# A change to a kernel

A Trainium2 kernel in raw Bass. Each change is traced through the code before it is run; then its result is given, and at the end why.

## The inputs

From the reference program:

~~~python
D_MODEL = 1024
BATCH = 1
SEQ = 1024
DEPTH = 1
SSM_WIDTH = D_MODEL // 2
SSM_GROUP = 16
SSM_GROUPS = SSM_WIDTH // SSM_GROUP
SSM_STATE = 64
N_HEADS = 8
HEAD_DIM = 64
ATTN_WIDTH = N_HEADS * HEAD_DIM
KV_DIM = HEAD_DIM
IDX_HEADS = 4
IDX_DIM = 64
INDEX_TOPK = 256
Q_BLOCK = 128
N_BRANCH = 2
D_FF = -(-8 * D_MODEL // (3 * 256)) * 256
RMS_EPS = 1e-6
DT_MIN = 1e-3
DT_MAX = 1e-1
IN_SIZES = (SSM_WIDTH, ATTN_WIDTH, KV_DIM, KV_DIM, IDX_HEADS * IDX_DIM, IDX_DIM, IDX_HEADS, N_BRANCH * D_MODEL)
IN_COLS = sum(IN_SIZES)
IN_SPLITS = tuple(int(s) for s in np.cumsum(IN_SIZES)[:-1])
DEPTH_2 = 2
SSD_HEAD_DIM = 64
SSD_WIDTH = D_MODEL
SSD_HEADS = SSD_WIDTH // SSD_HEAD_DIM
SSD_GROUPS = 4
SSD_STATE = 128
SSD_CONV = 4
SSD_CHUNK = 128
SSD_CONV_CH = SSD_WIDTH + 2 * SSD_GROUPS * SSD_STATE
DA_QK_DIM = 64
DA_V_DIM = 128
DA_HEADS = D_MODEL // DA_V_DIM
DA_QK_WIDTH = DA_HEADS * 2 * DA_QK_DIM
DA_WIDTH = DA_HEADS * DA_V_DIM
REL_BUCKETS = 32
REL_MAX_DIST = 128
def setup_inputs(seed=0):
    out = dict(first_inputs(seed))
    for name, value in second_inputs(seed + 1).items():
        if name != "x":
            out[name + "_2"] = value
    return out
def setup_inputs(seed=0):
    import zlib
    import numpy as np
    out = dict(_drawn_inputs(seed))
    spreads = {}
    factors = {'norm1_g': 3.127,
     'A_re': 8.0,
     'B_re': 3.105,
     'B_im': 3.172,
     'C_re': 3.15,
     'C_im': 3.205,
     'b_glu': 8.0,
     'q_norm_g': 8.0,
     'k_norm_g': 8.0,
     'idx_k_norm_g': 6.019}
    for name, (base, spread) in spreads.items():
        noise = np.random.default_rng([zlib.crc32(name.encode()), seed]).standard_normal(out[name].shape)
        drawn = base * np.exp(spread * noise) if base else spread * noise
        out[name] = __import__('jax').numpy.asarray(drawn.astype(out[name].dtype))
    for name, factor in factors.items():
        out[name] = (out[name] * factor).astype(out[name].dtype)
    return out
~~~

## The kernel

This version passes the check below. Parts that the changes do not touch are left out, as marked.

~~~python
from contextlib import ExitStack
import numpy as np
import concourse.bass as bass
from concourse import mybir
from concourse.alu_op_type import AluOpType as ALU
F32 = mybir.dt.float32
F32R = mybir.dt.float32r
U32 = mybir.dt.uint32
ACT = mybir.ActivationFunctionType
AX = mybir.AxisListType
P = 128
L = 1024
D = 1024
TT = L // P
KD = D // P
NC = 512
EPS = 1e-6
DMA = 16
HUGE = 1e30
class Place:
# ... lines 21 to 38 left out
            def _(pool):
                for first, end in runs:
                    pool.sem_clear(range(first, end))
    def sb(self, name, shape, dt=F32):
        return self.ctx.enter_context(self.nc.sbuf_tensor(f"{self.tag}_{name}", shape, dt))
    def ps(self, name, shape, dt=F32):
        return self.ctx.enter_context(self.nc.psum_tensor(f"{self.tag}_{name}", shape, dt))
    def sem(self, name):
        sem = self.ctx.enter_context(self.nc.semaphore(f"{self.tag}_{name}"))
        self.numbers.append(sem.num)
        return sem
    def store_sem(self, name):
        return self.nc.alloc_semaphore(f"{self.tag}_{name}")
class Link:
    def __init__(self, eng, sem):
        self.eng, self.sem, self.base, self.n = eng, sem, 0, 0
# ... lines 55 to 60 left out
    def wait(self):
        self.eng.wait_ge(self.sem, self.base + self.n)
# ... lines 63 to 65 left out
    def end(self, turns):
        assert self.n == self.per, (self.n, self.per)
# ... lines 68 to 77 left out
def pairs(eng, n, body):
    if n >= 4:
        with eng.Fori(0, n // 2) as r:
# ... lines 81 to 87 left out
def make_identity(nc, ident):
    with Place(nc, "id") as pl:
        zero = pl.sem("zeroed")
        made = pl.sem("made")
        with nc.Block() as block:
            @block.gpsimd
            def _(pool):
                pool.memset(ident[:, :], 0.0).then_inc(zero, 1)
                pool.wait_ge(zero, 1)
                pool.affine_select(out=ident[:, :], in_=ident[:, :], compare_op=ALU.not_equal, fill=1.0,
                                   base=0, pattern=[[-1, P]], channel_multiplier=1).then_inc(made, 1)
# ... lines 99 to 108 stand in the diff
        ld = [pl.sem(f"x_loaded{s}") for s in range(2)]
        g_ld = pl.sem("gain_loaded")
        summed = pl.sem("squares_summed")
# ... lines 112 to 118 stand in the diff
        stored = pl.sem("lo_stored")
# ... lines 120 to 161 stand in the diff
                pool.sem_inc(stored, 2)
                def body(t, s, r):
                    pool.wait_ge(hi, t + 1)
                    pool.tensor_tensor(XT[:, 1, :, bass.ds(t * P, P)], xg[:, s, :, :],
                                       XT[:, 0, :, bass.ds(t * P, P)].bitcast(F32), ALU.subtract).then_inc(stored, 1)
                pairs(pool, TT, body)
# ... lines 168 to 180 stand in the diff
        w = pl.sb("w", [P, 2, KD, NC])
        ws = pl.sb("ws", [P, 2, 2, KD, NC], F32R)
        stage = pl.sb("stage", [P, B, NC])
# ... lines 184 to 187 left out
        out_st = pl.store_sem("out_stored")
        staged = pl.sem("stage_free")
        summed = pl.sem("group_summed")
        moved = pl.sem("group_moved")
        def each(eng, work):
            done = 0
            for seg in segments:
                width = min(NC, seg[0].shape[1])
                chunks = seg[0].shape[1] // width
                assert done % 2 == 0 and width * chunks == seg[0].shape[1]
                pairs(eng, chunks, lambda c, s, r: work(c + done, s, r + done // 2, c * width, width, seg))
                done += chunks
        with nc.Block() as block:
            @block.sync
            def _(sp):
                def body(c, s, r, col, width, seg):
                    sp.wait_ge(split, c + 1)
                    sp.dma_start(w[:, s, :, :width],
                                 seg[0].rearrange("(k p) n -> p k n", p=P)[:, :, bass.ds(col, width)]).then_inc(w_ld[s], DMA)
                each(sp, body)
            @block.vector
            def _(dve):
                dve.sem_inc(split, 2)
                def body(c, s, r, col, width, seg):
                    dve.wait_ge(w_ld[s], (r + 1) * DMA)
                    dve.wait_ge(summed, G * c + G)
# ... lines 214 to 219 left out
            def _(pe):
                pe.sem_inc(summed, 2 * G)
                def body(c, s, r, col, width, seg):
                    pe.wait_ge(split, c + 3)
                    for g in range(G):
# ... lines 225 to 232 left out
                        mm.then_inc(summed, 1)
                each(pe, body)
            @block.scalar
            def _(act):
                act.sem_inc(moved, B)
                def body(c, s, r, col, width, seg):
                    n = NC if seg[2] else width
                    for g in range(G):
                        act.wait_ge(summed, c * G + g + 1 + 2 * G)
                        act.wait_ge(staged, c * G + g + 1)
                        act.activation(stage[:, g % B, :n], acc[:, g % B, :n], seg[3]).then_inc(moved, 1)
                each(act, body)
            @block.gpsimd
            def _(pool):
                pool.sem_inc(staged, B)
                def body(c, s, r, col, width, seg):
                    n = NC if seg[2] else width
                    for g in range(G):
# ... lines 251 to 255 left out
                        pool.dma_start(dst, stage[:, g % B, :n]).then_inc(out_st, DMA)
                        pool.wait_ge(out_st, (c * G + g + 1) * DMA)
                        pool.sem_inc(staged, 1)
                each(pool, body)
def reduce_tokens(nc, tag, AT, W, res, out):
# ... lines 261 to 265 left out
    with Place(nc, tag) as pl:
# ... lines 267 to 272 left out
        ld = [pl.sem(f"item_loaded{s}") for s in range(2)]
        res_ld = pl.store_sem("residual_loaded")
# ... lines 275 to 277 left out
        summed = pl.sem("tile_summed")
        added = pl.sem("tile_added")
        out_st = pl.store_sem("out_stored")
# ... lines 281 to 299 left out
                    def body(k, i, s, before, first, last):
                        sp.wait_ge(split, i + 1)
                        sp.dma_start(a[:, s, :, :], Av[bass.ds(k, 1)].rearrange("i p k t -> (i p) k t")).then_inc(ld[s], DMA)
                        sp.dma_start(w[:, s, :, :], Wv[bass.ds(k, 1), :, :, h * NC:(h + 1) * NC].rearrange(
                            "i p k n -> (i p) k n")).then_inc(ld[s], DMA)
# ... lines 305 to 327 left out
                    def body(k, i, s, before, first, last):
                        act.wait_ge(ld[s], (before + 1) * 2 * DMA)
                        act.wait_ge(used, i + 1)
                        act.activation(sa[:, s, 0, :, :], a[:, s, :, :], ACT.Copy)
                        act.activation(sw[:, s, 0, :, :], w[:, s, :, :], ACT.Copy).then_inc(rounded, 1)
# ... lines 333 to 336 left out
                def body(k, i, s, before, first, last):
                    dve.wait_ge(rounded, i + 1)
                    dve.tensor_tensor(sa[:, s, 1, :, :], a[:, s, :, :], sa[:, s, 0, :, :].bitcast(F32), ALU.subtract)
                    dve.tensor_tensor(sw[:, s, 1, :, :], w[:, s, :, :], sw[:, s, 0, :, :].bitcast(F32),
                                      ALU.subtract).then_inc(split, 1)
# ... lines 342 to 358 left out
def swiglu_up(nc, tag, XT, Wg, Wu, hT):
    F = Wg.shape[1]
    CW = 2 * P
    chunks, G = F // CW, 4
    Wgv = Wg.rearrange("(k p) n -> p k n", p=P)
    Wuv = Wu.rearrange("(k p) n -> p k n", p=P)
    with Place(nc, tag) as pl:
# ... lines 366 to 374 left out
        summed = pl.sem("group_summed")
        silu_done = pl.sem("silu_done")
        gated = pl.sem("group_gated")
        out_st = pl.sem("out_stored")
# ... lines 379 to 381 left out
            def _(sp):
                def body(c, s, r):
                    sp.wait_ge(split, c + 1)
                    sp.dma_start(w[:, s, 0, :, :], Wgv[:, :, bass.ds(c * CW, CW)]).then_inc(w_ld[s], DMA)
                    sp.dma_start(w[:, s, 1, :, :], Wuv[:, :, bass.ds(c * CW, CW)]).then_inc(w_ld[s], DMA)
                pairs(sp, chunks, body)
# ... lines 388 to 417 left out
                def body(c, s, r):
                    for g in range(G):
                        dve.wait_ge(silu_done, c * G + g + 1)
                        dve.wait_ge(h_free, c * G + g + 1)
                        dve.tensor_tensor(h[:, g % 2, :], acc[:, g % 2, 1, :], sil[:, g % 2, :],
                                          ALU.mult).then_inc(gated, 1)
# ... lines 424 to 435 left out
def merge_branches(nc, tag, ysT, yaT, Ws, Wa, gT, mT):
    KS = 4
    G = 2 * KD
# ... lines 439 to 446 left out
        g_ld = [pl.sem(f"gates_loaded{s}") for s in range(2)]
        summed = pl.sem("group_summed")
        gated = pl.sem("group_gated")
        merged = pl.sem("group_merged")
        out_st = pl.store_sem("out_stored")
# ... lines 452 to 498 left out
def s5_branch(nc, tag, p1, prm, ident, outT):
    with Place(nc, tag) as pl:
# ... lines 501 to 673 left out
            def _(pool):
                pool.memset(MT[:, :, :], 0.0).then_inc(pl_pool, 1)
                pool.wait_ge(pl_pool, 1)
# ... lines 677 to 717 left out
            def _(sp):
                sp.wait_ge(moved, len(groups))
                for s in range(S_T):
                    sp.dma_start(MT[s * S_CH:(s + 1) * S_CH, :, s * S_CH:P],
                                 K16[:, :, 0:P - s * S_CH]).then_inc(shifted, DMA)
                sp.wait_ge(shifted, S_T * DMA)
# ... lines 724 to 735 left out
            def _(sp):
                sp.dma_start(dsk[:, :], prm["D_skip"].partition_broadcast(P)).then_inc(d_ld, DMA)
            @block.gpsimd
            def _(pool):
                pool.wait_ge(d_ld, DMA)
                pool.tensor_tensor(uc[:, :, :], uc[:, :, :], dsk[:, :].unsqueeze(1).to_broadcast([P, S_T, S_W]),
                                   ALU.mult).then_inc(skip, 1)
                pool.wait_ge(skip, 1)
# ... lines 744 to 755 left out
            def _(act):
                for n in range(8):
                    act.wait_ge(win, n + 1)
                    i = n % 4
                    act.activation(w[:, n // 4, 4 * i:4 * i + 4, :], acc[:, n, :, :], ACT.Copy).then_inc(w_mv, 1)
# ... lines 761 to 803 left out
        out_st = pl.store_sem("out_stored")
        with nc.Block() as block:
            @block.sync
            def _(sp):
                sp.dma_start(wg[:, :, :], prm["w_glu"].rearrange("(k p) n -> p k n", p=P)).then_inc(glu_ld, DMA)
                sp.dma_start(bg[:, :], prm["b_glu"].rearrange("(k p) -> p k", p=P),
                             allow_slow_non_contiguous=True).then_inc(glu_ld, DMA)
# ... lines 811 to 866 left out
            def _(pool):
                for i in range(8):
                    n, h = i // 2, i % 2
                    pool.wait_ge(gated, i + 1)
                    pool.dma_start(outT[n * P:(n + 1) * P, h * NC:(h + 1) * NC],
                                   yT[:, n, h * NC:(h + 1) * NC]).then_inc(out_st, DMA)
                pool.wait_ge(out_st, 8 * DMA)
A_H, A_D = 8, 64
# ... lines 875 to 881 left out
def sparse_prepare(nc, tag, p1, gains, F, V, wi, ident):
    R = WI0 + I_H - Q0
    NH = A_H + 2
    with Place(nc, tag) as pl:
        row = pl.sb("row", [P, 2, R])
        xs = pl.sb("xs", [P, 2, 8, P])
        sq = pl.sb("sq", [P, 2, NH, A_D])
        st = pl.sb("st", [P, 2, 4, NH])
        gc = pl.sb("gc", [P, 8])
        pT = pl.ps("pT", [P, 2, 8, P])
        ld = [pl.sem(f"rows_loaded{s}") for s in range(2)]
        g_ld = pl.sem("gains_loaded")
        ones = pl.sem("ones_ready")
        squared = pl.sem("squared")
        mean = pl.sem("mean_ready")
        root = pl.sem("root_ready")
        copied = pl.sem("raw_columns_copied")
        inv = pl.sem("inverse_ready")
        scaled = pl.sem("rows_scaled")
# ... lines 901 to 903 left out
        with nc.Block() as block:
            @block.sync
            def _(sp):
                sp.wait_ge(ones, 1)
                for c0, n, g in ((0, 4, gains[0]), (4, 1, gains[1]), (7, 1, gains[2])):
                    for q in range(2):
                        for c in range(c0, c0 + n):
                            sp.dma_start(gc[q * A_D:(q + 1) * A_D, c:c + 1], g.rearrange("(d o) -> d o", o=1),
                                         allow_slow_non_contiguous=True).then_inc(g_ld, DMA)
                def body(t, s, r):
                    sp.wait_ge(scaled, t + 1)
                    sp.dma_start(row[:, s, :], p1[bass.ds(t * P, P), Q0:Q0 + R]).then_inc(ld[s], DMA)
                pairs(sp, TT, body)
            @block.gpsimd
            def _(pool):
                pool.memset(gc[:, :], 1.0).then_inc(ones, 1)
                def body(t, s, r):
                    pool.wait_ge(ld[s], (r + 1) * DMA)
                    pool.wait_ge(mean, t + 1)
                    for q0, n, c in ((0, A_H, 0), (A_H, 1, K0 - Q0), (A_H + 1, 1, KI0 - Q0)):
                        v = row[:, s, c:c + n * A_D].rearrange("p (h d) -> p h d", d=A_D)
                        last = pool.tensor_tensor(sq[:, s, q0:q0 + n, :], v, v, ALU.mult)
                    last.then_inc(squared, 1)
                pairs(pool, TT, body)
            @block.scalar
            def _(act):
                def body(t, s, r):
                    act.wait_ge(ld[s], (r + 1) * DMA)
# ... lines 932 to 937 left out
                    act.wait_ge(mean, t + 3)
                    act.activation(st[:, s, 2, :], st[:, s, 1, :], ACT.Sqrt).then_inc(root, 1)
                pairs(act, TT, body)
            @block.vector
            def _(dve):
                dve.sem_inc(scaled, 2)
                dve.sem_inc(stored, 2)
                dve.sem_inc(mean, 2)
                dve.wait_ge(g_ld, 12 * DMA)
                link = Link(dve, chain)
                def body(t, s, r):
# ... lines 949 to 951 left out
                    link(dve.tensor_reduce(st[:, s, 0, :], sq[:, s, :, :], AX.X, ALU.add))
                    dve.tensor_scalar(st[:, s, 1, :], st[:, s, 0, :], 1.0 / A_D, EPS, ALU.mult, ALU.add).then_inc(mean, 1)
                    dve.wait_ge(root, t + 1)
                    dve.reciprocal(st[:, s, 3, :], st[:, s, 2, :]).then_inc(inv, 1)
                    dve.wait_ge(inv, t + 1)
                    dve.wait_ge(turned, t + 1)
                    dve.wait_ge(copied, t + 1)
                    for q0, n, c, o in ((0, A_H, 0, 0), (A_H, 1, K0 - Q0, 4), (A_H, 1, K0 - Q0, 4.5),
                                        (A_H + 1, 1, KI0 - Q0, 7), (A_H + 1, 1, KI0 - Q0, 7.5)):
                        dst = xs[:, s, :, :].rearrange("p a b -> p (a b)")[:, int(o * P):int(o * P) + n * A_D]
                        last = dve.tensor_tensor(dst.rearrange("p (h d) -> p h d", d=A_D),
                                                 row[:, s, c:c + n * A_D].rearrange("p (h d) -> p h d", d=A_D),
                                                 st[:, s, 3, q0:q0 + n].unsqueeze(2).to_broadcast([P, n, A_D]), ALU.mult)
                    last.then_inc(scaled, 1)
                    dve.wait_ge(turned, t + 3)
                    dve.tensor_tensor(F[:, :, bass.ds(t * P, P)], pT[:, s, :, :],
                                      gc[:, :].unsqueeze(2).to_broadcast([P, 8, P]), ALU.mult).then_inc(stored, 1)
                    if s == 1:
                        link.end(TT // 2)
                pairs(dve, TT, body)
            @block.tensor
            def _(pe):
                pe.sem_inc(turned, 2)
                def body(t, s, r):
                    pe.wait_ge(scaled, t + 3)
                    pe.wait_ge(stored, t + 1)
                    for k in range(8):
                        last = pe.transpose(pT[:, s, k, :], xs[:, s, k, :], ident[:, :])
                    last.then_inc(turned, 1)
                pairs(pe, TT, body)
def masks_and_gates(nc, tag, F, wi, M, XT, Wg, gT):
    FIRST = TOPK // P
    CW, G, B = 2 * P, 4, 4
# ... lines 985 to 992 stand in the diff
        score = pl.sb("score", [P, 2, L])
        work = pl.sb("work", [P, L])
# ... lines 995 to 1013 left out
        split = pl.sem("w_split")
        summed = pl.sem("group_summed")
# ... lines 1016 to 1029 stand in the diff
                def load(c, s):
                    sp.dma_start(w[:, s, :, :], Wv[:, :, bass.ds(c * CW, CW)]).then_inc(w_ld[s], DMA)
                def store(c):
                    for g in range(G):
                        sp.wait_ge(moved, c * G + g + 1 + B)
                        sp.sem_inc(passed_sp, 1)
                        sp.dma_start(gT[bass.ds(c * CW + (g // 2) * P, P), (g % 2) * NC:(g % 2 + 1) * NC],
                                     stage[:, g % B, :]).then_inc(out_st, DMA)
                        sp.wait_ge(out_st, (c * G + g + 1) * DMA)
# ... lines 1039 to 1042 left out
                def body(c, s, r):
                    sp.wait_ge(split, c + 1)
                    sp.sem_inc(passed_sp, 1)
                    load(c + 2, s)
                    store(c)
                pairs(sp, chunks - 2, body)
                store(chunks - 2)
                store(chunks - 1)
            @block.tensor
            def _(pe):
                pe.sem_inc(summed, 2 * G)
                def score_of(b):
# ... lines 1055 to 1064 left out
                def gates_of(c, s):
                    pe.wait_ge(split, c + 1)
                    for g in range(G):
                        m, h = g // 2, g % 2
# ... lines 1069 to 1075 stand in the diff
                def score_of(b):
                    w = (blocks[b] + 1) * P
                    for h in range(I_H):
# ... lines 1079 to 1082 left out
                                       ACT.Relu).then_inc(relu, 1)
                def gates_of(c, s):
                    for g in range(G):
# ... lines 1086 to 1092 stand in the diff
                def score_block(b):
                    qb = blocks[b]
                    w = (qb + 1) * P
# ... lines 1096 to 1107 left out
                for b, qb in enumerate(blocks):
                    w = (qb + 1) * P
                    if b + 1 < NB:
# ... lines 1111 to 1126 left out
            def _(pool):
                def split_chunk(c):
                    s = c % 2
                    pool.wait_ge(w_ld[s], (c // 2 + 1) * DMA)
                    if c >= 2:
                        pool.wait_ge(summed, G * c + G)
# ... lines 1133 to 1135 left out
                def hide(b):
                    qb = blocks[b]
                    pool.wait_ge(scored, b + 1)
                    d = score[:, b % 2, qb * P:(qb + 1) * P]
                    pool.affine_select(out=d, in_=d, compare_op=ALU.is_ge, fill=UNSEEN, base=0, pattern=[[-1, P]],
                                       channel_multiplier=1).then_inc(hid, 1)
                n = mask_at(FIRST)
                pool.memset(M[:, 0:n], 0.0).then_inc(zeroed, 1)
                pool.wait_ge(zeroed, 1)
                for qb in range(FIRST):
# ... lines 1146 to 1159 stand in the diff
    N = 2 * TT
    with Place(nc, tag) as pl:
        raw = pl.sb("raw", [P, 2, L])
# ... lines 1163 to 1187 left out
        summed = pl.sem("values_summed")
        inv = pl.sem("inverse_ready")
# ... lines 1190 to 1193 left out
        out_st = pl.store_sem("out_stored")
        with nc.Block() as block:
            @block.sync
            def _(sp):
                def body(h, s, r):
                    sp.wait_ge(x_split, h + 1)
                    sp.sem_inc(passed_sp, 1)
                    for rows in (slice(0, A_D), slice(A_D, P)):
                        for a in range(2):
                            sp.dma_start(raw[rows, a:a + 1, :], F[a * A_D:(a + 1) * A_D, bass.ds(h, 1), :]).then_inc(raw_ld, DMA)
                pairs(sp, PAIRS, body)
            @block.gpsimd
            def _(pool):
# ... lines 1207 to 1217 left out
                def body(h, s, r):
                    subtract(h, s)
                    pool.wait_ge(o_mv, (h + 1) * TT + 1)
                    pool.dma_start(yT[bass.ds(h * P, P), :], yo[:, :]).then_inc(out_st, DMA)
                    pool.wait_ge(out_st, (h + 1) * DMA)
                    pool.sem_inc(yo_free, 1)
                pairs(pool, PAIRS, body)
            @block.tensor
            def _(pe):
                pe.sem_inc(turned, 2)
                pe.sem_inc(summed, 2)
                pe.sem_inc(o_tr, 2)
                pe.wait_ge(k_split, 1)
                def body(h, s, r):
# ... lines 1232 to 1247 left out
                    def values(i):
# ... lines 1249 to 1255 left out
                        mm.then_inc(summed, 1)
                    def turn_output(qb):
                        pe.wait_ge(normed, h * N + 2 * qb + 6)
                        pe.transpose(pO[:, 1, P:2 * P], o[:, qb % 2, :], ident[:, :]).then_inc(o_tr, 1)
# ... lines 1260 to 1316 left out
            def _(act):
# ... lines 1318 to 1323 left out
                def body(h, s, r):
                    def exps(i):
# ... lines 1326 to 1330 left out
                        act.activation(E[:, a, 0:w], S[:, i % 4, 0:w], ACT.Exp, bias=mx[:, i % 4, 1:2],
                                       accum_out=mx[:, i % 4, 2:3]).then_inc(expd, 1)
# ... lines 1333 to 1348 left out
def conv_silu(nc, tag, tile0, tiles, xbcT, cw, cb, ident, featT, tok):
    with Place(nc, tag) as pl:
# ... lines 1351 to 1356 left out
        pT = pl.ps("pT", [P, 2, TT, P])
        w_ld = pl.sem("weights_loaded")
        ld = [pl.sem(f"x_loaded{s}") for s in range(2)]
# ... lines 1360 to 1365 left out
        out_st = pl.store_sem("out_stored")
# ... lines 1367 to 1377 left out
                def body(c, s, r):
                    sp.wait_ge(conved, c + 1)
                    sp.dma_start(x[:, s, CONV - 1:], xbcT[bass.ds((tile0 + c) * P, P), :]).then_inc(ld[s], DMA)
# ... lines 1381 to 1420 left out
                def body(c, s, r):
                    pe.wait_ge(act_d, c + 3)
                    pe.wait_ge(moved, c + 1)
                    for k in range(TT):
                        mm = pe.transpose(pT[:, s, k, :], f[:, s, k * P:(k + 1) * P], ident[:, :])
                    mm.then_inc(turned, 1)
# ... lines 1427 to 1465 left out
            def _(sp):
                sp.dma_start(pr[:, DT, :, :], dt.rearrange("(c p) h -> p c h", p=P)).then_inc(loaded, DMA)
                for i, n in ((0, "dt_bias"), (1, "A_log"), (3, "D")):
                    sp.dma_start(hd[:, i, :], prm[n].partition_broadcast(P)).then_inc(loaded, DMA)
                sp.dma_start(nw[:, :], prm["norm_w"].rearrange("(k p) -> p k", p=P),
                             allow_slow_non_contiguous=True).then_inc(loaded, DMA)
                sp.wait_ge(loaded, 5 * DMA)
# ... lines 1473 to 1516 left out
            def _(pe):
                pe.wait_ge(made, 5)
                pe.wait_ge(a_in, 1)
                pe.matmul(ps0[:, 0, :], tri[:, :], p2[A0], start=True, stop=True, skip_group_check=True).then_inc(sums, 1)
                pe.matmul(ps0[:, 1, :], ones[:, :], p2[A0], start=True, stop=True, skip_group_check=True).then_inc(sums, 1)
# ... lines 1522 to 1541 left out
        ld = [pl.sem(f"chunk_loaded{s}") for s in range(2)]
# ... lines 1543 to 1545 left out
        xs = pl.sem("decayed_x_ready")
# ... lines 1547 to 1553 left out
        yd = pl.sem("diagonal_ready")
# ... lines 1555 to 1558 left out
        sq = pl.sem("squares_summed")
# ... lines 1560 to 1565 left out
        out_st = pl.store_sem("out_stored")
# ... lines 1567 to 1575 left out
                def body(c, s, r):
                    sp.wait_ge(tr, 2 * c + 2)
                    sp.dma_start(X[:, s, :], xbt[bass.ds(c * P, P), 0:XB2]).then_inc(ld[s], DMA)
                    sp.dma_start(BC[:, s, :, :], bcT[:, bass.ds(c * P, P)].rearrange("(g n) l -> n g l", n=P)
                                 ).then_inc(ld[s], DMA)
                    sp.dma_start(Z[:, s, :], z[bass.ds(c * P, P), :]).then_inc(ld[s], DMA)
# ... lines 1582 to 1786 left out
            def _(pe):
                pe.wait_ge(wided, 1)
                for h in range(D_H):
                    if h >= 2:
                        pe.wait_ge(moved, h - 1)
                    pe.matmul(acc[:, h % 2, 0:SKEW], wide[:, h, :], oh[:, :], start=True, stop=True).then_inc(ready, 1)
            @block.scalar
            def _(act):
                for h in range(D_H):
                    act.wait_ge(ready, h + 1)
                    act.activation(rows[:, h, :], acc[:, h % 2, 0:SKEW], ACT.Copy).then_inc(moved, 1)
                act.wait_ge(dot, 1)
                act.activation(ls[:, 2:4], ls[:, 0:2], ACT.Exp).then_inc(expd, 1)
# ... lines 1800 to 1834 left out
        inv = pl.sem("weights_ready")
# ... lines 1836 to 1839 left out
        summed = pl.sem("values_summed")
# ... lines 1841 to 1850 left out
        out_st = pl.store_sem("out_stored")
# ... lines 1852 to 2119 left out
def linear_recurrence(nc, tag, qfT, ig, lower, masks, norm_w, ident, yT):
# ... lines 2121 to 2123 left out
    with Place(nc, tag) as pl:
# ... lines 2125 to 2129 left out
        F = pl.sb("F", [P, 2, L])
        V = pl.sb("V", [P, 2, C, R_D])
        G = pl.sb("G", [P, 2, C, R_D])
# ... lines 2133 to 2188 left out
            def _(act):
                act.wait_ge(l_in, 1)
                act.activation(lw[:, 0:2, :], lw[:, 0:2, :], ACT.Exp).then_inc(l_ex, 1)
        q_ld = [pl.sem(f"head_loaded{s}") for s in range(2)]
        v_ld = [pl.sem(f"values_loaded{s}") for s in range(2)]
        g_ld = [pl.sem(f"gates_loaded{s}") for s in range(2)]
# ... lines 2195 to 2198 left out
        ds = pl.sem("exponents_ready")
# ... lines 2200 to 2221 left out
        out_st = pl.sem("out_stored")
# ... lines 2223 to 2236 left out
        def chunks(x):
            return x.rearrange("p (c t) -> p c t", t=P)
        with nc.Block() as block:
# ... lines 2240 to 2265 left out
            def _(pe):
# ... lines 2267 to 2269 left out
                def body(n, s, r, steps):
                    A, B, Cs = ("A" in steps), ("B" in steps), ("C" in steps)
                    m, sb = n - 1, 1 - s
                    for j in range(K):
# ... lines 2274 to 2284 left out
                        if B:
# ... lines 2286 to 2291 left out
                            pe.matmul(pS[:, j % 2, 0:R_D], KT[:, sb, j, :], V[:, sb, j, :], start=True, stop=True,
                                      skip_group_check=True)
# ... lines 2294 to 2321 left out
            def _(dve):
# ... lines 2323 to 2326 left out
                def body(n, s, r, steps):
# ... lines 2328 to 2335 left out
                    if Cs:
                        dve.wait_ge(sqd, (n - 1) * C + 2)
                        dve.tensor_scalar(hs[:, s, 1, :], hs[:, s, 0, :], 1.0 / R_D, EPS, ALU.mult, ALU.add).then_inc(hm, 1)
# ... lines 2339 to 2341 left out
                    if Cs:
                        dve.wait_ge(hr, n - 1)
                        dve.reciprocal(hs[:, s, 3, :], hs[:, s, 2, :]).then_inc(hi, 1)
# ... lines 2345 to 2384 left out
            def _(act):
                act.sem_inc(sqd, 2)
                def body(n, s, r, steps):
# ... lines 2388 to 2393 left out
                    if Cs:
                        act.wait_ge(hm, n - 1)
                        act.activation(hs[:, s, 2, :], hs[:, s, 1, :], ACT.Sqrt).then_inc(hr, 1)
                    for j in range(K):
# ... lines 2398 to 2400 left out
                        if A and j == 0:
                            act.wait_ge(ks, n + 1)
                            act.activation(F[:, s, :], BB[:, :], ACT.Exp)
                            act.activation(EL[:, s, :].unsqueeze(2), chunks(BB[:, :])[:, :, P - 1:P], ACT.Exp)
# ... lines 2405 to 2416 left out
                        if B:
# ... lines 2418 to 2420 left out
                            act.activation(junk[:, j % 2, :], pO[:, j % 2, 0:R_D], ACT.Square,
                                           accum_out=hs[:, sb, 0, j:j + 1]).then_inc(sqd, 1)
                items(body)(act)
            @block.gpsimd
            def _(pool):
                pool.sem_inc(hg, 2)
                def body(n, s, r, steps):
                    A, Cs = ("A" in steps), ("C" in steps)
                    for j in range(LEVELS):
                        if A:
# ... lines 2431 to 2434 left out
                            elif j >= 2:
# ... lines 2436 to 2440 left out
                        if A and j == 0:
                            pool.wait_ge(kt, n * 2 + 1)
                            b = chunks(BB[:, :])
                            pool.tensor_tensor(chunks(KE[:, :]), b[:, :, P - 1:P].to_broadcast([P, C, P]), b,
                                               ALU.subtract).then_inc(bl, 1)
                        if Cs and j == 1:
                            pool.wait_ge(hn, n - 1)
                            pool.wait_ge(g_ld[s], r * DMA)
                            pool.tensor_tensor(O[:, s, :, :], O[:, s, :, :], G[:, s, :, :], ALU.mult).then_inc(hg, 1)
                items(body)(pool)
def norm_tokens(nc, tag, x, g, out):
    with Place(nc, tag) as pl:
        xin = pl.sb("xin", [P, 2, D])
        y = pl.sb("y", [P, 2, D])
        sq = pl.sb("sq", [P, 2, D])
        st = pl.sb("st", [P, 2, 4])
        gb = pl.sb("gb", [P, D])
        ld = [pl.sem(f"x_loaded{s}") for s in range(2)]
        g_ld = pl.sem("gain_loaded")
        summed = pl.sem("squares_summed")
        mean = pl.sem("mean_ready")
        root = pl.sem("root_ready")
        inv = pl.sem("inverse_ready")
        scaled = pl.sem("rows_scaled")
        out_st = pl.store_sem("out_stored")
        y_free = pl.sem("y_free")
        with nc.Block() as block:
            @block.sync
            def _(sp):
                sp.dma_start(gb[:, :], g.partition_broadcast(P)).then_inc(g_ld, DMA)
                def body(t, s, r):
                    sp.wait_ge(scaled, t + 1)
                    sp.dma_start(xin[:, s, :], x[bass.ds(t * P, P), :]).then_inc(ld[s], DMA)
                pairs(sp, TT, body)
            @block.scalar
            def _(act):
                def body(t, s, r):
                    act.wait_ge(ld[s], (r + 1) * DMA)
                    act.wait_ge(inv, t + 1)
                    act.activation(sq[:, s, :], xin[:, s, :], ACT.Square, accum_out=st[:, s, 0:1]).then_inc(summed, 1)
                    act.wait_ge(mean, t + 1)
                    act.activation(st[:, s, 2:3], st[:, s, 1:2], ACT.Sqrt).then_inc(root, 1)
                pairs(act, TT, body)
            @block.vector
            def _(dve):
                dve.sem_inc(scaled, 2)
                dve.sem_inc(inv, 2)
                dve.wait_ge(g_ld, DMA)
                def body(t, s, r):
                    dve.wait_ge(summed, t + 1)
                    dve.tensor_scalar(st[:, s, 1:2], st[:, s, 0:1], 1.0 / D, EPS, ALU.mult, ALU.add).then_inc(mean, 1)
                    dve.wait_ge(root, t + 1)
                    dve.reciprocal(st[:, s, 3:4], st[:, s, 2:3]).then_inc(inv, 1)
                    dve.wait_ge(inv, t + 3)
                    dve.wait_ge(y_free, t + 1)
                    dve.scalar_tensor_tensor(y[:, s, :], xin[:, s, :], st[:, s, 3:4], gb[:, :], ALU.mult,
                                             ALU.mult).then_inc(scaled, 1)
                pairs(dve, TT, body)
            @block.gpsimd
            def _(pool):
                pool.sem_inc(y_free, 2)
                def body(t, s, r):
                    pool.wait_ge(scaled, t + 3)
                    pool.dma_start(out[bass.ds(t * P, P), :], y[:, s, :]).then_inc(out_st, DMA)
                    pool.wait_ge(out_st, (t + 1) * DMA)
                    pool.sem_inc(y_free, 1)
                pairs(pool, TT, body)
Z_AT, XBC_AT, DT_AT = 0, X2, X2 + XB2 + G2 * N2
QK_AT = DT_AT + H2
V_AT = QK_AT + 2 * D
GATE_AT = V_AT + D
def build_program(nc, a, out):
    def scratch(name, *shape):
        return nc.dram_tensor(name, shape, F32, kind="Internal").ap()
    p1 = scratch("first_projection", L, WI0 + I_H)
    gT = scratch("gates", 2 * D, L)
    ysT, yaT, mT = scratch("y_ssm", S_W, L), scratch("y_att", A_H * A_D, L), scratch("merged", D, L)
    x1, hT, x2 = scratch("x1", L, D), scratch("hidden", a["w_ffn_gate"].shape[2], L), scratch("x2", L, D)
    z, xbcT, dt = scratch("z", L, X2), scratch("xbc", XB2 + G2 * N2, L), scratch("dt", L, H2)
    xbt, bcT = scratch("x_b", L, 2 * X2), scratch("b_c", 2 * G2 * N2, L)
    qkT, vg, skew = scratch("q_k", 2 * D, L), scratch("v_g", L, 2 * D), scratch("skew", P * D_H * SKEW)
    yT, x3 = scratch("y_even", 2 * D, L), scratch("x3", L, D)
    qfT, ig = scratch("q_f", 2 * R_W, L), scratch("i_g", L, 2 * R_W)
    yhT, x4 = scratch("y_odd", R_W, L), scratch("x4", L, D)
    with ExitStack() as ctx:
        ident = ctx.enter_context(nc.sbuf_tensor("ident", [P, P], F32))
        make_identity(nc, ident)
        def layer_input(tag, x, g, projections):
            with Place(nc, tag) as pl:
                XT = pl.sb("XT", [P, 2, KD, L], F32R)
                norm_to_features(nc, tag + "_norm", x, g, XT, ident)
                projections(XT)
        w = a["w_in"][0]
        def first(XT):
# ... lines 2535 to 2537 left out
            with Place(nc, "att") as pl:
                F = pl.sb("F", [P, 8, L])
# ... lines 2540 to 2542 left out
                sparse_prepare(nc, "ap", p1, (a["q_norm_g"][0], a["k_norm_g"][0], a["idx_k_norm_g"][0]), F, V, wi, ident)
                masks_and_gates(nc, "am", F, wi, M, XT, w[:, WI0 + I_H:], gT)
                sparse_attend(nc, "aa", F, V, M, ident, yaT)
# ... lines 2546 to 2548 left out
        s5_branch(nc, "s5", p1, s5, ident, ysT)
# ... lines 2550 to 2607 left out
~~~

## The check

Each version is built for the chip and then run in the instruction-level simulator with its race detector on. The run must end, and the outputs must be finite and agree with the reference within bounds. A version can fail by a data race, a semaphore race, a deadlock, NaN or inf, wrong values, a read of memory that it has not written, or a refusal by the build. The simulator fills memory that was never written with NaN and refuses most reads of bytes that still belong to an earlier tile.

## Change 1, to the kernel above

~~~diff
--- before.py
+++ after.py
@@ -99,10 +99,10 @@
                 pool.wait_ge(made, 1)
 def norm_to_features(nc, tag, x, g, XT, ident):
     with Place(nc, tag) as pl:
-        xin = pl.sb("xin", [P, 2, D])
-        xs = pl.sb("xs", [P, 2, D])
+        xin = pl.sb("xin", [P, TT, D])
         sq = pl.sb("sq", [P, 2, D])
-        st = pl.sb("st", [P, 2, 4])
+        st = pl.sb("st", [P, 4, TT])
+        dg = pl.sb("dg", [P, 2, P])
         gc = pl.sb("gc", [P, KD])
         xg = pl.sb("xg", [P, 2, KD, P])
         pT = pl.ps("pT", [P, 2, KD, P])
@@ -112,7 +112,7 @@
         mean = pl.sem("mean_ready")
         root = pl.sem("root_ready")
         inv = pl.sem("inverse_ready")
-        scaled = pl.sem("rows_scaled")
+        diag = pl.sem("diagonal_ready")
         turned = pl.sem("rows_transposed")
         gained = pl.sem("features_scaled")
         hi = pl.sem("hi_stored")
@@ -120,42 +120,46 @@
         with nc.Block() as block:
             @block.sync
             def _(sp):
-                sp.dma_start(gc[:, :], g.rearrange("(k p) -> p k", p=P),
-                             allow_slow_non_contiguous=True).then_inc(g_ld, DMA)
-                def body(t, s, r):
-                    sp.wait_ge(scaled, t + 1)
-                    sp.dma_start(xin[:, s, :], x[bass.ds(t * P, P), :]).then_inc(ld[s], DMA)
-                pairs(sp, TT, body)
+                for t in range(TT):
+                    sp.dma_start(xin[:, t, :], x[t * P:(t + 1) * P, :]).then_inc(ld[t % 2], DMA)
+                    if t == 1:
+                        sp.dma_start(gc[:, :], g.rearrange("(k p) -> p k", p=P),
+                                     allow_slow_non_contiguous=True).then_inc(g_ld, DMA)
             @block.scalar
             def _(act):
+                act.sem_inc(summed, 2)
+                for t in range(TT):
+                    act.wait_ge(ld[t % 2], (t // 2 + 1) * DMA)
+                    act.wait_ge(summed, t + 1)
+                    act.activation(sq[:, t % 2, :], xin[:, t, :], ACT.Square, accum_out=st[:, 0, t:t + 1]).then_inc(summed, 1)
+                act.wait_ge(mean, 1)
+                act.activation(st[:, 2, :], st[:, 1, :], ACT.Sqrt).then_inc(root, 1)
                 def body(t, s, r):
-                    act.wait_ge(ld[s], (r + 1) * DMA)
-                    act.wait_ge(inv, t + 1)
-                    act.activation(sq[:, s, :], xin[:, s, :], ACT.Square,
-                                   accum_out=st[:, s, 0:1]).then_inc(summed, 1)
-                    act.wait_ge(mean, t + 1)
-                    act.activation(st[:, s, 2:3], st[:, s, 1:2], ACT.Sqrt).then_inc(root, 1)
                     act.wait_ge(gained, t + 3)
                     act.activation(XT[:, 0, :, bass.ds(t * P, P)], xg[:, s, :, :], ACT.Copy).then_inc(hi, 1)
                 pairs(act, TT, body)
             @block.vector
             def _(dve):
-                dve.sem_inc(scaled, 2)
                 dve.sem_inc(gained, 2)
-                dve.sem_inc(inv, 2)
+                dve.wait_ge(summed, TT + 2)
+                dve.tensor_scalar(st[:, 1, :], st[:, 0, :], 1.0 / D, EPS, ALU.mult, ALU.add).then_inc(mean, 1)
+                dve.wait_ge(root, 1)
+                dve.reciprocal(st[:, 3, :], st[:, 2, :]).then_inc(inv, 1)
+                dve.wait_ge(inv, 1)
                 dve.wait_ge(g_ld, DMA)
-                def body(t, s, r):
-                    dve.wait_ge(summed, t + 1)
-                    dve.tensor_scalar(st[:, s, 1:2], st[:, s, 0:1], 1.0 / D, EPS, ALU.mult, ALU.add).then_inc(mean, 1)
-                    dve.wait_ge(root, t + 1)
-                    dve.reciprocal(st[:, s, 3:4], st[:, s, 2:3]).then_inc(inv, 1)
-                    dve.wait_ge(inv, t + 3)
+                def diagonal(t, s):
                     dve.wait_ge(turned, t + 1)
-                    dve.tensor_scalar(xs[:, s, :], xin[:, s, :], st[:, s, 3:4], None, ALU.mult).then_inc(scaled, 1)
+                    dve.tensor_scalar(dg[:, s, :], ident[:, :], st[:, 3, bass.ds(t, 1)], None, ALU.mult).then_inc(diag, 1)
+                def gain(t, s):
                     dve.wait_ge(turned, t + 3)
                     dve.wait_ge(stored, t + 1)
                     dve.tensor_tensor(xg[:, s, :, :], pT[:, s, :, :],
                                       gc[:, :].unsqueeze(2).to_broadcast([P, KD, P]), ALU.mult).then_inc(gained, 1)
+                def body(t, s, r):
+                    if s == 0:
+                        diagonal(t, 0)
+                        diagonal(t + 1, 1)
+                    gain(t, s)
                 pairs(dve, TT, body)
             @block.gpsimd
             def _(pool):
@@ -168,13 +172,14 @@
             @block.tensor
             def _(pe):
                 pe.sem_inc(turned, 2)
-                def body(t, s, r):
-                    pe.wait_ge(scaled, t + 3)
+                for t in range(TT):
+                    s = t % 2
+                    pe.wait_ge(diag, t + 1)
                     pe.wait_ge(gained, t + 1)
                     for k in range(KD):
-                        last = pe.transpose(pT[:, s, k, :], xs[:, s, k * P:(k + 1) * P], ident[:, :])
+                        last = pe.matmul(pT[:, s, k, :], xin[:, t, k * P:(k + 1) * P], dg[:, s, :], start=True, stop=True,
+                                         skip_group_check=True)
                     last.then_inc(turned, 1)
-                pairs(pe, TT, body)
 def project(nc, tag, XT, segments):
     G, B = 8, 4
     with Place(nc, tag) as pl:
@@ -985,8 +990,12 @@
     chunks = Wg.shape[1] // CW
     blocks = list(range(FIRST, TT))
     NB = len(blocks)
-    looped = 4
-    assert 0 < chunks - looped <= NB - 2 and (chunks - looped) % 2 == 0
+    between = (1, 2, 2)
+    assert NB == len(between) + 3 and chunks > sum(between)
+    order = [("scores", b) for b in range(3)]
+    for b, n in enumerate(between):
+        order += [("gates", sum(between[:b]) + i) for i in range(n)] + [("scores", b + 3)]
+    order += [("gates", c) for c in range(sum(between), chunks)]
     Wv = Wg.rearrange("(k p) n -> p k n", p=P)
     with Place(nc, tag) as pl:
         rel = pl.sb("rel", [P, I_H, L])
@@ -1016,14 +1025,12 @@
         moved = pl.sem("group_moved")
         staged = pl.sem("stage_free")
         out_st = pl.sem("out_stored")
-        def in_turn(eng, score_of, gates_of):
-            for b in range(min(3, NB)):
-                score_of(b)
-            for c in range(chunks - looped):
-                gates_of(c, c % 2)
-                if c + 3 < NB:
-                    score_of(c + 3)
-            pairs(eng, looped, lambda c, s, r: gates_of(c + chunks - looped, s))
+        def in_turn(score_of, gates_of):
+            for what, i in order:
+                if what == "scores":
+                    score_of(i)
+                else:
+                    gates_of(i, i % 2)
         with nc.Block() as block:
             @block.sync
             def _(sp):
@@ -1069,7 +1076,7 @@
                         pe.wait_ge(moved, c * G + g + 1)
                         split_product(pe, g_acc[:, g, :], lambda p, k: ws[:, s, p, k, m * P:(m + 1) * P],
                                       lambda p, k: XT[:, p, k, h * NC:(h + 1) * NC], range(KD)).then_inc(summed, 1)
-                in_turn(pe, score_of, gates_of)
+                in_turn(score_of, gates_of)
             @block.scalar
             def _(act):
                 act.sem_inc(moved, B)
@@ -1086,7 +1093,7 @@
                         act.wait_ge(summed, c * G + g + 1 + 2 * G)
                         act.wait_ge(staged, c * G + g + 1)
                         act.activation(stage[:, g, :], g_acc[:, g, :], ACT.Sigmoid).then_inc(moved, 1)
-                in_turn(act, score_of, gates_of)
+                in_turn(score_of, gates_of)
             @block.vector
             def _(dve):
                 link = Link(dve, chain)
@@ -1146,14 +1153,16 @@
                     m = M[:, mask_at(qb) + qb * P:mask_at(qb) + (qb + 1) * P]
                     pool.affine_select(out=m, in_=m, compare_op=ALU.is_ge, fill=-HUGE, base=0, pattern=[[-1, P]],
                                        channel_multiplier=1).then_inc(causal, 1)
+                split_chunk(0)
                 hide(0)
-                split_chunk(0)
                 hide(1)
                 split_chunk(1)
-                for c in range(2, chunks):
-                    if c < NB:
-                        hide(c)
-                    split_chunk(c)
+                for what, i in order[3:]:
+                    if what == "scores":
+                        hide(i - 1)
+                    elif i + 2 < chunks:
+                        split_chunk(i + 2)
+                hide(NB - 1)
                 pool.wait_ge(causal, FIRST)
 def sparse_attend(nc, tag, F, V, M, ident, yT):
     PAIRS = A_H // 2
~~~

### Trace

1. The diff, in order.
 - norm_to_features buffers: `xin` becomes [P, TT, D], `xs` goes, `st` becomes [P, 4, TT], `dg` [P, 2, P] is new, and semaphore `scaled` gives way to `diag`.
 - SP: eight row loads on `ld[t % 2]` with no wait between them, and the gain load after the second.
 - ACT: eight Square passes first, then one Sqrt, then the copies to `XT`.
 - DVE: one mean and one reciprocal for all tiles, then `diagonal` twice and `gain` per pair.
 - PE: matmul of `xin` by `dg` into `pT`, in place of transposes.
 - masks_and_gates: a list `order` drives PE and ACT, and the Pool order of `split_chunk` and `hide` changes.

2. Space. `xin` is 8*1024*4 = 32 KiB per partition, XT 64, `sq` 8, `xg` 8, `dg` 1, `ident` 0.5, and `st` and `gc` small: about 114 KiB in this scope, well below the limit. `pT` is 2*8*128*4 = 8 KiB, four PSUM banks, unchanged.

3. SP loads. The new text is `for t in range(TT): sp.dma_start(xin[:, t, :], x[t * P:(t + 1) * P, :]).then_inc(ld[t % 2], DMA)`. There is no `wait_ge` in that loop. The increments on `ld[0]` come from loads 0, 2, 4, 6; on `ld[1]` from loads 1, 3, 5, 7. All can be in flight together. The removed loop had `sp.wait_ge(scaled, t + 1)` with `scaled` started at 2, so load 2 was issued only after tile 0 had been loaded, waited for and scaled. That wait went with the block.

4. Consumer of those semaphores: `act.wait_ge(ld[t % 2], (t // 2 + 1) * DMA)`.
 - t=0 waits for ld[0] >= 16, t=2 for 32, t=4 for 48, t=6 for 64.
 - Can the value 16 be reached without load 0 having landed? Each load's 16 comes as separate increments from the DMA engines. The Trainium skill's DMA page says that with two DMAs in flight on one semaphore, an intermediate wait can pass because the later DMA's early engine completions fill the count, and that completion is not FIFO per issuing engine.
 - So 15 increments of load 0 plus one of load 2 meet the t=0 wait, while part of `xin[:, 0, :]` is not written. Only the waits for 64 count everything.
 - The distinct slots in `xin` prevent overwriting, but do nothing for the count. The wait for 16 can be met by different increments, and no printed line orders load 2 after ACT's first wait.

5. Would a later line close it? ACT's Square at t=0 reads `xin[:, 0, :]` directly after that wait, and nothing else precedes it. `act.wait_ge(summed, t + 1)` is met at 1 by ACT's own `sem_inc(summed, 2)`. The suspicion stands.

6. `gc`: its own semaphore `g_ld` has one load, and DVE waits for DMA on it before any `gain`. Closed.

7. Statistics. `summed` starts at 2 and reaches 10; DVE waits for TT + 2 = 10, so all eight `st[:, 0, t]` are complete. Then `mean` 1, `root` 1, `inv` 1 chain DVE, ACT, DVE, with a wait at each hop. `sq[:, t % 2]` at t=2 waits summed >= 3, which is the t=0 Square. Ordered.

8. Arithmetic of the matmul. It computes lhsT.T @ rhs with lhsT = tokens by features of tile t and rhs = the diagonal of inverse roots, giving features by tokens scaled per token. This is what the transpose of `xs` gave. Both operands are F32 in SBUF, and each output is 128 columns inside one bank. `start=True` on each k clears bits, not data, and no group accumulates over several matmuls.

9. `dg` and `pT` reuse.
 - `diagonal(2, 0)` waits turned >= 3 and `diagonal(3, 1)` waits >= 4. `turned` starts at 2, so PE tiles 0 and 1 are finished.
 - PE at t=2 waits diag >= 3 and gained >= 3, so `gain(0)` has read `pT[:, 0]`.
 - Last trip: diagonals 6 and 7 need turned 7 and 8, then gains 6 and 7 need 9 and 10. PE supplies 10 in total. No cycle.
 - `xg[:, s]` at t=2 waits stored >= 3, which is Pool's tile 0, itself after `hi` 1.

10. masks_and_gates counts. D = 1024 gives 8 chunks of 256; FIRST = 2, so NB = 6 = 3 + 3, and 8 > 5. Both assertions hold. `order` is s0 s1 s2 g0 s3 g1 g2 s4 g3 g4 s5 g5 g6 g7: six scores and eight gates, each index once and increasing.

11. Pool sequence: split0, hide0, hide1, split1, split2, hide2, split3, split4, hide3, split5, split6, hide4, split7, hide5. All six hides and eight splits are present.
 - Can it lock? split2 waits summed >= 12, that is gates 0 done, which PE issues after scores 2. split4 waits for gates 2, which stand before scores 4. split5 waits for gates 3, behind scores 4. split7 waits for gates 5, behind scores 5, with hide4 already issued.
 - DVE scores block b+1 before selecting in block b, as `if b + 1 < NB` suggests; the relu buffer waits are left out. On that order scores 4 need block 3 scored, which needs only hides 0 and 1, both earlier in Pool. Scores 5 need block 4 scored, hence hide2, also earlier.
 - SP's `load(c + 2, s)` then `store(c)` stays ahead of each split: load 4 follows store 1, which needs gates 1, earlier than gates 2. No cycle in the printed lines.

12. Weighing. The gates reorder, the matmul form and the buffer turns hold. The certain defect is in the first new block: several loads in flight on `ld[0]` and on `ld[1]` with intermediate thresholds 16, 32 and 48. It is structural and does not depend on values. It would be reported as a semaphore race, since a wait can be met by different increments; a data race on `xin` is the other name it could receive. The forecast is a failure of the semaphore kind at the first norm_to_features.

Verdict before the run: it fails with a semaphore race (chance of passing: 7 in 100).

### Result

The version failed with a semaphore race.

~~~text
SemaphoreRace: Activation (I-102) waits for semaphore $102 l0_norm_x_loaded0 >= 16, which can be met by SP (I-89) (incremented it to 16) and also by SP (I-96) (incremented it to 64): on hardware the wait may pass after either.
~~~

## Trying a fix

Steps 3 and 4 found it: Activation I-102 is the tile 0 wait on $102, `ld[0]`, for 16. SP I-89 is load 0; I-96, which reaches 64, is load 6. `ld[1]` has the same slip, so every tile needs its own semaphore.

~~~diff
--- before.py
+++ after.py
@@ -107,5 +107,5 @@
         xg = pl.sb("xg", [P, 2, KD, P])
         pT = pl.ps("pT", [P, 2, KD, P])
-        ld = [pl.sem(f"x_loaded{s}") for s in range(2)]
+        ld = [pl.sem(f"x_loaded{t}") for t in range(TT)]
         g_ld = pl.sem("gain_loaded")
         summed = pl.sem("squares_summed")
@@ -122,5 +122,5 @@
             def _(sp):
                 for t in range(TT):
-                    sp.dma_start(xin[:, t, :], x[t * P:(t + 1) * P, :]).then_inc(ld[t % 2], DMA)
+                    sp.dma_start(xin[:, t, :], x[t * P:(t + 1) * P, :]).then_inc(ld[t], DMA)
                     if t == 1:
                         sp.dma_start(gc[:, :], g.rearrange("(k p) -> p k", p=P),
@@ -130,5 +130,5 @@
                 act.sem_inc(summed, 2)
                 for t in range(TT):
-                    act.wait_ge(ld[t % 2], (t // 2 + 1) * DMA)
+                    act.wait_ge(ld[t], DMA)
                     act.wait_ge(summed, t + 1)
                     act.activation(sq[:, t % 2, :], xin[:, t, :], ACT.Square, accum_out=st[:, 0, t:t + 1]).then_inc(summed, 1)
~~~

Each load semaphore now receives 16 from one DMA, and its only wait asks for all 16, so no other load can satisfy it. The loads stay in flight together. The scope takes six more semaphores, likely within the 256 on the core, of which some are reserved. The first fault could still hide one in the matmul form or the reordered gates, whose left-out waits cannot be recounted; the printed counts agree, so a pass is likely. Chance of passing: 85 in 100.

The patched version passed the check.

The run confirms that one semaphore per load clears the race and that the matmul and the gates order also pass with it; no run tested those two alone, and the patched version was not run on a chip. The patch cures the fault, keeps all loads in flight and gives up only six semaphores. "every tile needs its own semaphore" is too strong: restoring a paced load, or waiting for the full 64 before reading, would also cure it: the first orders a later load after the earlier wait, the second leaves no increment uncounted.

## Why change 1 failed

The rule, from the message, is that a wait must not be satisfiable by different unordered increments. The DMA page gives the hardware reason: up to 16 engines finish independently. It reports stale data from such sharing on trn2, so a chip could be harmed too; this kernel was not run there.

Before the change, `sp.wait_ge(scaled, t + 1)` placed each later load on a semaphore after the wait for the one before it.

The trace in hindsight. The forecast was right. Step 4 decided it, with step 3 naming the removed `scaled` wait.

Step 10 is false in "D = 1024 gives 8 chunks of 256": 1024 / 256 is 4. The gate weight has N_BRANCH * D_MODEL = 2048 columns, and 2048 / 256 gives 8, so its assertions and order stand. Step 5's "directly after that wait" is false: `act.wait_ge(summed, t + 1)` lies between, though 2 already meets it.

Step 11 rested on left-out DVE lines and a guess from `if b + 1 < NB`. The failing message settles nothing about the gates order. The patched version passes, and its edits leave that order and the diagonal matmul alone, so those doubts close for the simulator.

To carry over. When a change prefetches several DMAs and drops the wait that paced them, check each semaphore they share: a threshold below the total of all increments in flight does not say which load has landed.
